# A change to a kernel

A Trainium2 kernel in raw Bass. Each change is traced through the code before it is run; then its result is given, and at the end why.

## The inputs

From the reference program:

~~~python
D_MODEL = 1024
BATCH = 1
SEQ = 512
DEPTH = 2
MIX_WIDTH = D_MODEL
CONV_WIDTH = MIX_WIDTH // 2
CONV_GROUPS = 8
CONV_K = 3
RET_HEADS = 4
RET_WIDTH = MIX_WIDTH - CONV_WIDTH
RET_HEAD_DIM = RET_WIDTH // RET_HEADS
CHUNK = 128
D_FF = 4 * D_MODEL
ROPE_BASE = 10000.0
EPS = 1e-6
N_MOD = 6
IN_SIZES = (CONV_WIDTH, CONV_WIDTH, CONV_WIDTH, RET_WIDTH, RET_WIDTH, RET_WIDTH, RET_WIDTH)
IN_COLS = sum(IN_SIZES)
IN_SPLITS = [int(s) for s in np.cumsum(IN_SIZES)[:-1]]
kernel_name = "hybrid_shortconv_retention_adaln_trunk"
_drawn_inputs = setup_inputs
def setup_inputs(seed: int = 0) -> dict:
    key = jax.random.key(seed)
    ks = jax.random.split(key, 14)
    f32 = jnp.float32
    x = jax.random.normal(ks[0], (BATCH, SEQ, D_MODEL), f32)
    c = jax.random.normal(ks[1], (BATCH, D_MODEL), f32)
    norm1_g = 1.0 + 0.05 * jax.random.normal(ks[2], (DEPTH, D_MODEL), f32)
    w_in = jax.random.normal(ks[3], (DEPTH, D_MODEL, IN_COLS), f32) * D_MODEL ** -0.5
    conv_w = jax.random.normal(ks[4], (DEPTH, CONV_K, CONV_WIDTH), f32) * CONV_K ** -0.5
    ret_norm_g = 1.0 + 0.05 * jax.random.normal(ks[5], (DEPTH, RET_WIDTH), f32)
    w_out = jax.random.normal(ks[6], (DEPTH, MIX_WIDTH, D_MODEL), f32) * MIX_WIDTH ** -0.5
    norm2_g = 1.0 + 0.05 * jax.random.normal(ks[7], (DEPTH, D_MODEL), f32)
    w_up = jax.random.normal(ks[8], (DEPTH, D_MODEL, D_FF), f32) * D_MODEL ** -0.5
    w_down = jax.random.normal(ks[9], (DEPTH, D_FF, D_MODEL), f32) * D_FF ** -0.5
    w_ada = jax.random.normal(ks[10], (DEPTH, D_MODEL, N_MOD * D_MODEL), f32) * (0.5 * D_MODEL ** -0.5)
    b_ada = 0.02 * jax.random.normal(ks[11], (DEPTH, N_MOD * D_MODEL), f32)
    final_g = 1.0 + 0.05 * jax.random.normal(ks[12], (D_MODEL,), f32)
    return {"x": x, "c": c, "norm1_g": norm1_g, "w_in": w_in, "conv_w": conv_w,
            "ret_norm_g": ret_norm_g, "w_out": w_out, "norm2_g": norm2_g,
            "w_up": w_up, "w_down": w_down, "w_ada": w_ada, "b_ada": b_ada,
            "final_g": final_g}
def setup_inputs(seed=0):
    import zlib
    import numpy as np
    out = dict(_drawn_inputs(seed))
    spreads = {}
    factors = {'ret_norm_g': 5.365}
    for name, (base, spread) in spreads.items():
        noise = np.random.default_rng([zlib.crc32(name.encode()), seed]).standard_normal(out[name].shape)
        drawn = base * np.exp(spread * noise) if base else spread * noise
        out[name] = __import__('jax').numpy.asarray(drawn.astype(out[name].dtype))
    for name, factor in factors.items():
        out[name] = (out[name] * factor).astype(out[name].dtype)
    return out
~~~

## The kernel

This version passes the check below. Parts that the changes do not touch are left out, as marked.

~~~python
from contextlib import ExitStack
import concourse.bass as bass
from concourse import mybir
P = 128
D = 1024
T = 512
DEPTH = 2
KT = D // P
HEADS = 4
EPS = 1e-6
SLOTS = 4
UNITS = 100
STEPS = UNITS // SLOTS
MODS = 6 * KT
TOKEN_TILES = T // P
HALVES = (slice(0, T // 2), slice(T // 2, T))
# ... lines 17 to 24 left out
PAIRS = 13
# ... lines 26 to 28 left out
U_PLAIN, U_PAIR, U_LAST = 40, 48, 96
EA_QK, EA_HEAD, EA_UP, EA_PAIR = 0, 8, 16, 22
EA = EA_PAIR + 3 * PAIRS
ED_HEAD, ED_OUT, ED_DOWN = 0, 8, 20
ED_LAST = ED_DOWN + 7 * KT
ED = ED_LAST + 2 * KT
XS_H, XS_Y, XS_H2, XS_U = 0, 16, 24, 40
XS = 72
# ... lines 37 to 44 left out
def trunk(nc, xT, c_cols, weights, ada, params, bias, final_g, identity, tables, outT, out_rows):
    with ExitStack() as ctx:
# ... lines 47 to 107 left out
        w_raw = sb("w_raw", [P, SLOTS, D])
# ... lines 109 to 145 left out
        buf_a = sb("buf_a", [P, 2, T])
# ... lines 147 to 152 left out
        ps = ctx.enter_context(nc.psum_tensor("ps", [P, 8, T], F32))
# ... lines 154 to 158 left out
        QK_BANK = (4, 5, 2, 3)
        LAST_BANK = ((0, 1, 2, 3, 6, 7, 0, 1), (2, 3, 6, 7, 2, 3, 6, 7))
        S1, S2, S3, S4 = range(4)
        T1, T2, T3, T4 = range(4)
        C11, M7, C12, C21 = range(4)
        s_one, u4 = c_act[:, T:2 * T], c_act[:, 0:T]
        D11, D7, D12, D21 = 4, 5, 6, 7
# ... lines 166 to 192 left out
        evac_act = sem("evac_act")
# ... lines 194 to 202 left out
        pair_ps = sem("pair_ps")
        pair_copied = sem("pair_copied")
        c2_added = sem("c2_added")
        s_raw, s_hi_done, s_split = sem("s_raw"), sem("s_hi_done"), sem("s_split")
        t_raw, t_hi_done, t_split = sem("t_raw"), sem("t_hi_done"), sem("t_split")
        down_ps, down_copied, down_step = sem("down_ps"), sem("down_copied"), sem("down_step")
        down_raw_free = sem("down_raw_free")
        ds_raw, ds_hi_done, ds_split = sem("ds_raw"), sem("ds_hi_done"), sem("ds_split")
        vt_raw, vt_hi_done, vt_split = sem("vt_raw"), sem("vt_hi_done"), sem("vt_split")
# ... lines 212 to 229 left out
        def below(value, limit, size=1):
            if isinstance(value, int):
                return value
            return nc.s_assert_within(value, 0, limit - size,
                                      skip_runtime_bounds_check_because="under If(l < DEPTH - 1) or If(h < HEADS - 1)")
        @block.sync
        def _(sp):
            def load_weight(l, step, j, free=True, also=None):
                u = l * UNITS + step * SLOTS + (SLOTS + j)
                if also is not None:
                    sp.wait_ge(*also)
                    if j:
                        sp.sem_inc(down_raw_free, 1)
                if free:
                    sp.wait_ge(w_lo_done, u + 1)
                sp.dma_start(w_raw[:, j, :], weights[bass.ds(below(u, DEPTH * UNITS), 1), :, :].rearrange("a p n -> p (a n)")
                             ).then_inc(w_in[j], 16)
            def load_ada(b, slot, since):
                sp.wait_ge(ada_done, b + (SLOTS - since + 1))
                sp.dma_start(ada_raw[:, slot, :],
                             ada[bass.ds(below(b + FIRST_MODS, DEPTH * MODS), 1), :, :].rearrange("a p n -> p (a n)")
                             ).then_inc(ada_in[slot], 16)
# ... lines 252 to 260 stand in the diff
                        load_ada(b + a, a % since, since)
            sp.dma_start(c_col[:, 0, :], c_cols).then_inc(c_in, 16)
            sp.dma_start(ident[:], identity).then_inc(c_in, 16)
            def load_x(i):
                sp.dma_start(x[:, 4 * i:4 * i + 4, :], xT[:, 4 * i:4 * i + 4, :]
                             ).then_inc(x_in[i], 16)
            def load_shift(k):
# ... lines 268 to 283 left out
            for l in range(DEPTH):
# ... lines 285 to 294 left out
                at = slice(0, HEADS * T)
                sp.dma_start(tab[:, at], tables[:, at]).then_inc(decay_in, 16)
                load_step(l, 1, 4, b0 + 4)
                load_step(l, 2, 4, b0 + 8)
                with sp.Fori(0, HEADS) as i:
                    load_step(l, i + 3, 2, b0 + i * 2 + 12, since=2)
# ... lines 301 to 309 left out
                load_step(l, 8, 0, 0)
                load_step(l, 9, 0, 0)
                load_step(l, 10, 0, 0)
                for j in range(2):
                    load_ada(b0 + (30 + j), j, 2)
                with sp.Fori(0, 3) as i:
                    for q in range(4):
                        def rows():
                            if l < DEPTH - 1:
                                for a in range(2):
                                    load_ada(b0 + i * 6 + (32 + 2 * q + a), a, 2)
                        load_step(l, i * 4 + (11 + q), 0, 0, summed=i * 16 + (l * 4 * PAIRS + 4 * q + 4),
                                  down=i * 16 + (4 * q + 8) if l == DEPTH - 1 and q % 2 == 0 else None)
                        if q < 2:
                            rows()
                        if q == 2:
                            with sp.If(i < 2):
                                rows()
                load_step(l, 23, 0, 0, summed=(l + 1) * 4 * PAIRS, down=56 if l == DEPTH - 1 else None)
                if l < DEPTH - 1:
                    load_step(l, 24, 0, 0)
            for i in range(2):
                sp.wait_ge(out_ready, i + 1)
# ... lines 333 to 341 left out
        def _(pe):
            def three(bank, j, k, hi, lo, first, last, at=WHOLE, high=w_hi, low=w_lo):
                out, hi, lo = ps[:, bank, at], hi[:, at], lo[:, at]
# ... lines 345 to 348 left out
            def unit(u, j, bank, hi, lo, k0=0, first=True, last=True, high=w_hi, low=w_lo):
# ... lines 350 to 430 left out
            def down(u, u_split, evac, group):
                pe.wait_ge(xs_lo, u_split)
                for j in (2, 3):
                    pe.wait_ge(w_lo_done, u + (j + SLOTS + 1))
                    if j == 2:
                        pe.wait_ge(evac_dve, evac)
# ... lines 437 to 441 left out
            def last_mean(n, part, added):
# ... lines 443 to 447 left out
                for t in PART_TILES[part]:
                    mm = nc.tensor.matmul(ps[:, STAT, t:t + 1], buf_a[:, 1, t * P:(t + 1) * P], mean_d[:],
                                          start=False, stop=True, skip_group_check=True)
                mm.then_inc(stat_ps, 1)
            def down_half(j, half, evac, n, added, last):
                for m in (2 * j, 2 * j + 1):
                    bank = LAST_BANK[half][m]
                    if half == 0 and m >= 4:
                        pe.wait_ge(evac_dve, evac + (0 if m < 6 else m - 5))
                    if half:
                        pe.wait_ge(evac_dve, evac + (m + 3 if m < 4 else m + 5))
                    for k in range(CHUNK):
                        mm = three(bank, j, CHUNK * (m % 2) + k, u_hi[:, CHUNK + k, :], u_lo[:, CHUNK + k, :],
                                   k == 0, k == CHUNK - 1, HALVES[half])
                        if half and m == 1 and k == 1:
                            if last:
                                last_mean(n, 0, added + KT - 1)
                            else:
                                mean_squares(n, 0, added + KT)
                    if half and m == 2:
                        spread(n, 0)
                    if half and m % 2:
# ... lines 470 to 476 stand in the diff
                        wh, wl = w_high[:, k * P:(k + 1) * P], w_low[:, k * P:(k + 1) * P]
                        nc.tensor.matmul(out, wh, high(k), start=first and k == 0, stop=False, skip_group_check=True)
                        nc.tensor.matmul(out, wh, low(k), start=False, stop=False, skip_group_check=True)
                        mm = nc.tensor.matmul(out, wl, high(k), start=False, stop=k == 3, skip_group_check=True)
                    return mm
                def raw(bank, j, part, k0, half, first=False):
                    cols = slice(part * T, (part + 1) * T)
                    return product(bank, w_hi[:, j, cols], w_lo[:, j, cols], lambda k: h_hi[:, k0 + k, HALVES[half]],
                                   lambda k: h_lo[:, k0 + k, HALVES[half]], first)
                def mixed(bank, w_high, w_low, t, first=False):
                    return product(bank, w_high, w_low, lambda k: t_hi[:, t, k, :], lambda k: t_lo[:, t, k, :], first)
                pe.wait_ge(evac_act, evac)
                pe.wait_ge(c2_added, l * (2 * PAIRS) + p * 2 + 4)
                pe.wait_ge(w_lo_done, u + (SLOTS + 1))
                raw(C11, 0, 0, 0, 0, first=True).then_inc(pair_ps, 1)
# ... lines 492 to 501 stand in the diff
                mixed(C21, w_hi[:, 1, T:2 * T], w_lo[:, 1, T:2 * T], T4).then_inc(pair_ps, 1)
                pe.wait_ge(s_split, l * (4 * PAIRS) + p * 4 + 4)
                pe.wait_ge(pair_copied, l * (4 * PAIRS) + p * 4 + 4)
                product(C12, s_hi[:, S4, :], s_lo[:, S4, :], lambda k: h_hi[:, 4 + k, HALVES[1]],
                        lambda k: h_lo[:, 4 + k, HALVES[1]]).then_inc(pe_unit, 2)
            def down_pair(u, u_split, evac, group, i, c):
                def product(bank, w_high, w_low, high, low, first=False):
                    for m in range(2):
                        out = ps[:, bank, HALVES[m]]
                        for k in range(2):
                            at = slice((2 * m + k) * P, (2 * m + k + 1) * P)
# ... lines 513 to 521 left out
                def raw(bank, j, part, b, first=False):
                    cols = slice(part * T, (part + 1) * T)
                    return product(bank, w_hi[:, j, cols], w_lo[:, j, cols], *block(b), first=first)
                def mixed(bank, w_high, w_low, t, first=False):
                    return product(bank, w_high, w_low, lambda k: vt_hi[:, t, k, :], lambda k: vt_low(t)[:, k, :], first)
                def summed(count):
                    pe.wait_ge(ds_split, i * 16 + 2 * (4 * c + count))
                def copied(count):
                    pe.wait_ge(down_copied, i * 6 + (3 * c + count - 3))
                pe.wait_ge(xs_lo, u_split)
                pe.wait_ge(evac_dve, evac)
                pe.wait_ge(w_lo_done, u + (2 + SLOTS + 1))
                raw(D11, 2, 0, B11, first=True).then_inc(down_ps, 1)
# ... lines 535 to 539 left out
                mixed(D12, s_hi[:, S2, :], s_lo[:, S2, :], T2).then_inc(down_ps, 1)
                raw(D11, 2, 1, B21).then_inc(down_ps, 1)
                summed(3)
                copied(2)
                mixed(D12, s_hi[:, S1, :], s_lo[:, S1, :], T1).then_inc(down_ps, 1)
                pe.wait_ge(w_lo_done, u + (3 + SLOTS + 1))
                mixed(D21, w_hi[:, 3, T:2 * T], w_lo[:, 3, T:2 * T], T4).then_inc(down_ps, 1)
                summed(4)
                copied(3)
                product(D12, s_hi[:, S4, :], s_lo[:, S4, :], *block(B22)).then_inc(pe_unit, 2)
# ... lines 550 to 600 left out
            for l in range(DEPTH):
                u0, ea, ed, xs = l * UNITS, l * EA, l * ED, l * XS
                for j in range(2 * SLOTS):
                    if j in (2, 3):
                        pe.wait_ge(v_centered, l * TOKEN_TILES + j)
                    elif j >= SLOTS:
                        pe.wait_ge(evac_act, ea + (EA_QK + j - SLOTS + 1))
# ... lines 608 to 610 left out
                with pe.Fori(0, HEADS) as h:
                    uh = u0 + h * SLOTS + U_HEAD
                    pe.wait_ge(evac_act, ea + h * 2 + (EA_HEAD - 1))
# ... lines 614 to 630 left out
                    pe.wait_ge(evac_act, ea + h * 2 + EA_HEAD)
# ... lines 632 to 667 left out
                first_step(u0 + U_UP, xs + XS_H2, n, added + SQ_MIX)
                for j in range(2):
                    pe.wait_ge(evac_act, ea + (EA_UP + j + 1))
                    unit(u0 + (U_PLAIN + j), j, j, h_hi, h_lo)
                down(u0 + U_PLAIN, xs + (XS_U + CHUNK), ed + (2 + ED_DOWN), 0)
                pair(u0 + (U_PLAIN + 4), l, 0, ea + EA_PAIR)
                down(u0 + (U_PLAIN + 4), xs + (XS_U + CHUNK), ed + (2 + ED_DOWN + 4), 0)
# ... lines 675 to 681 stand in the diff
                            down_pair(u, u_split, evac, 1 - q // 2, i, q // 2 + 1)
                        else:
                            down(u, u_split, evac, 1 - q // 2)
                n, added = l * 2 + 2, l * SQ + SQ_MIX
                pe.wait_ge(evac_act, ea + EA)
                pe.wait_ge(c2_added, l * (2 * PAIRS) + (2 * PAIRS + 4))
                pe.wait_ge(xs_lo, xs + (XS_U + 32))
# ... lines 689 to 709 left out
        def _(act):
            def split_hi(l, step, j, cols=slice(0, D)):
# ... lines 712 to 714 left out
                nc.scalar.copy(w_hi[:, j, cols], w_raw[:, j, cols]).then_inc(w_hi_done, 1)
            def pe_has(l, u):
                act.wait_ge(pe_unit, l * UNITS + u + (SLOTS + 1))
# ... lines 718 to 732 left out
            def square(added, s, xk, at=WHOLE):
                act.wait_ge(ssum_added, added + s + 1)
                nc.scalar.activation(buf_a[:, s % 2, at], xk, ACT.Square).then_inc(sq_ready, 1)
# ... lines 736 to 768 left out
            for m in range(KT):
# ... lines 770 to 773 left out
                if m == 3:
                    for i in range(2):
                        act.wait_ge(c_ps, i + 1)
                        nc.scalar.copy(c_act[:, HALVES_D[i]], ps[:, 6 + i, :]).then_inc(c_ready, 1)
            def first_split(j):
                act.wait_ge(w_in[j], 16)
                nc.scalar.copy(w_hi[:, j, :], w_raw[:, j, :]).then_inc(w_hi_done, 1)
# ... lines 781 to 808 left out
            for l in range(DEPTH):
                for j in range(SLOTS):
                    if j < 2 or l > 0:
# ... lines 812 to 817 left out
                        nc.scalar.copy((w_hi if l else v_hi)[:, j, :], w_raw[:, j, :]).then_inc(w_hi_done, 1)
                    else:
                        split_hi(l, 0, j)
                if l > 0:
                    act.wait_ge(evac_dve, l * ED + 2)
                    for i in range(2):
                        nc.scalar.copy(ps[:, 6 + i, :], c_act[:, HALVES_D[i]]).then_inc(c_ready, 1)
                for i in range(2):
                    for j in range(SLOTS):
                        bank = QK_BANK[j]
# ... lines 828 to 831 left out
                        nc.scalar.copy(buf_a[:, j % 2, :], ps[:, bank, :]).then_inc(evac_act, 1)
# ... lines 833 to 835 left out
                def v_high(h, n):
                    act.wait_ge(v_centered, l * TOKEN_TILES + (TOKEN_TILES + 1))
                    act.wait_ge(o_ps, n + 1)
                    nc.scalar.copy(vc_hi[:], v_tok[:, bass.ds(h, 1), :].rearrange("p a t -> p (a t)")).then_inc(vc_hi_done, 1)
                act.wait_ge(ada_done, l * ADAS + (SLOTS + EARLY))
                v_high(0, l * HEADS)
                with act.Fori(0, HEADS) as h:
# ... lines 843 to 845 left out
                    nc.scalar.copy(gr[:], ps[:, 0, :]).then_inc(evac_act, 1)
                    for jt in range(TOKEN_TILES):
                        act.wait_ge(s_ready, l * 16 + h * 4 + (jt + 1))
                        decayed = slice(S_AT[jt], S_AT[jt] + T - jt * P)
                        nc.scalar.copy(sT_hi[:, decayed], s_T[:, decayed]).then_inc(sT_hi_done, 1)
                    split_hi(l, h + 3, 0)
                    pe_has(l, h * 4 + (U_HEAD + 1))
                    nc.scalar.copy(cc, ps[:, 1, :]).then_inc(evac_act, 1)
# ... lines 854 to 856 left out
                    nc.scalar.activation(buf_a[:, 0, :], ps[:, O, :], ACT.Square).then_inc(osq_ready, 1)
                    act.wait_ge(osq_ready, n + 1)
                    nc.scalar.copy(osq_hi[:], buf_a[:, 0, :]).then_inc(osq_hi_done, 1)
# ... lines 860 to 863 left out
                    nc.scalar.activation(buf_a[:, 1, :], ps[:, STAT, :], ACT.Sqrt, bias=eps[:, 0:1]).then_inc(std_ready, 1)
# ... lines 865 to 867 left out
                    nc.scalar.copy(y_hi[:, bass.ds(h * 2, 1), :].rearrange("p a t -> p (a t)"), conv).then_inc(xs_hi, 1)
# ... lines 869 to 883 left out
                def relu(tile, bank, j):
                    pe_has(l, j)
                    nc.scalar.activation(buf_a[:, tile % 2, :], ps[:, bank, :], ACT.Relu).then_inc(evac_act, 1)
                def u_square(tile, base, evac):
                    act.wait_ge(evac_act, l * EA + evac)
                    act.wait_ge(xs_lo, l * XS + base + (XS_U + tile - (3 if l == DEPTH - 1 and tile >= 4 else 1)))
                    nc.scalar.activation(u_full(l, tile), buf_a[:, tile % 2, :], ACT.Square).then_inc(rsq_ready, 1)
                def u_high(tile, base, slot):
                    act.wait_ge(rsq_ready, l * 32 + base + (tile + 1))
                    nc.scalar.copy(u_hi[:, slot, :], u_full(l, tile)).then_inc(xs_hi, 1)
                def t_high(t):
                    act.wait_ge(t_raw, l * 5 + 5)
                    nc.scalar.copy(t_hi[:, t, :, :], t_full[:, t, :, :]).then_inc(t_hi_done, 1)
                def s_high(p, at, index):
                    act.wait_ge(s_raw, l * (4 * PAIRS) + p * 4 + index)
                    nc.scalar.copy(s_hi[:, at, :], s_full[:, at, :]).then_inc(s_hi_done, 1)
# ... lines 900 to 914 left out
                def pair_step(i, q):
                    p, step = i * 4 + q, i * 4 + (10 + q)
                    evac = i * 12 + (EA_PAIR + 3 * q)
                    tile = 2 * q + 6
                    def pair_has(count):
                        act.wait_ge(pair_ps, l * (6 * PAIRS) + i * 24 + (6 * q + count))
                    pair_has(1)
                    nc.scalar.copy(ps[:, C12, HALVES[0]], ps[:, C11, HALVES[0]]).then_inc(pair_copied, 1)
                    pair_has(2)
                    nc.scalar.copy(buf_a[:, 1, HALVES[0]], ps[:, M7, HALVES[0]]).then_inc(pair_copied, 1)
                    pair_has(3)
                    nc.scalar.copy(ps[:, C21, HALVES[0]], ps[:, C12, HALVES[0]]).then_inc(pair_copied, 1)
                    pair_has(4)
                    nc.scalar.activation(buf_a[:, 0, HALVES[0]], ps[:, C11, HALVES[0]], ACT.Relu).then_inc(evac_act, 1)
                    pair_has(5)
                    nc.scalar.copy(buf_a[:, 1, HALVES[1]], ps[:, C12, HALVES[0]]).then_inc(pair_copied, 1)
                    split_hi(l, step, 3)
                    def next_high(*which):
                        for at, index in which:
                            s_high(p + 1, at, index)
# ... lines 935 to 940 left out
                    nc.scalar.activation(buf_a[:, 0, HALVES[1]], ps[:, C12, HALVES[0]], ACT.Relu
                                         ).then_inc(evac_act, 1)
                    split_hi(l, step + 1, 0)
                    u_square(tile, i * 8, evac + 2)
                    act.wait_ge(c2_added, l * (2 * PAIRS) + i * 8 + (2 * q + 6))
                    nc.scalar.activation(buf_a[:, 1, :], buf_a[:, 1, :], ACT.Relu).then_inc(evac_act, 1)
# ... lines 947 to 956 left out
                def both_step(i, q):
                    p, step = i * 4 + q, i * 4 + (10 + q)
                    evac = i * 12 + (EA_PAIR + 3 * q)
                    tile = 2 * q + 6
                    plain, c = q % 2, q // 2
                    def pair_has(count):
                        act.wait_ge(pair_ps, l * (6 * PAIRS) + i * 24 + (6 * q + count))
                    def pair_done():
                        pe_has(l, i * 16 + (U_PAIR + 4 * q - 3))
                    def down_has(count):
                        act.wait_ge(down_ps, i * 12 + (6 * c + count))
                    def sum_high(p, at):
                        made, source = {S3: (2, s_full[:, S3, :]), S2: (3, s_full[:, S2, :]), S1: (4, s_one),
                                        S4: (4, w_raw[:, 1, 0:T])}[at]
                        act.wait_ge(s_raw, l * (4 * PAIRS) + p * 4 + made)
                        nc.scalar.copy(s_hi[:, at, :], source).then_inc(s_hi_done, 1)
                    def down_sum_high(at):
                        made, source = {S3: (2, s_full[:, S3, :]), S2: (3, s_full[:, S2, :]), S1: (3, s_one),
                                        S4: (4, w_raw[:, 3, 0:T])}[at]
                        act.wait_ge(ds_raw, i * 8 + (4 * c + made))
                        nc.scalar.copy(s_hi[:, at, :], source).then_inc(ds_hi_done, 1)
                    def next_high(*which):
                        if q < 4:
                            for at in which:
                                sum_high(p + 1, at)
                        else:
# ... lines 983 to 1057 stand in the diff
                    with act.Fori(0, 3) as i:
                        for q in range(1, 5):
                            pair_step(i, q)
                else:
                    both_step(0, 0)
# ... lines 1063 to 1070 stand in the diff
                    nc.scalar.copy(v_all_hi[:, j, :], w_raw[:, j, :]).then_inc(w_hi_done, 1)
                split_hi(l, 23, 3)
                if l < DEPTH - 1:
                    pe_has(l, U_LAST - 3)
                    act.wait_ge(ada_done, ADAS + SLOTS)
                    v_split(0)
                    v_split(1)
# ... lines 1078 to 1084 left out
                def last_square(part, m):
# ... lines 1086 to 1089 left out
                    nc.scalar.activation(buf_a[:, m % 2, at], x[:, m, at], ACT.Square).then_inc(sq_ready, 1)
# ... lines 1091 to 1117 left out
        def _(dve):
# ... lines 1119 to 1122 left out
            def pe_has(l, u):
                dve.wait_ge(pe_unit, l * UNITS + u + (SLOTS + 1))
            def reduce_ada(use, slot, j, pair, by=c_act[:]):
                dve.wait_ge(ada_in[slot], use * 16 + 16)
                if j == 0:
                    dve.wait_ge(mod_added, pair + KT)
# ... lines 1129 to 1131 left out
            def add_bias(pair, col):
                dve.wait_ge(ada_done, pair * 2 + (SLOTS + 2))
# ... lines 1134 to 1136 left out
            def early_ada(l, b):
                pair = l * (MODS // 2) + b // 2
# ... lines 1139 to 1322 left out
            for l in range(DEPTH):
# ... lines 1324 to 1431 left out
                def u_low(tile, base, slot):
                    xs_low(l, base + (XS_U + tile), u_lo[:, slot, :], u_full(l, tile), u_hi[:, slot, :])
# ... lines 1434 to 1470 left out
                def s_seen(p, count):
                    dve.wait_ge(s_raw, l * (4 * PAIRS) + p * 4 + count)
# ... lines 1473 to 1520 left out
                def pair_step(i, q):
                    p, step = i * 4 + q, i * 4 + (10 + q)
                    tile = 2 * q + 6
                    def pair_has(count):
                        dve.wait_ge(pair_ps, l * (6 * PAIRS) + i * 24 + (6 * q + count))
# ... lines 1526 to 1539 left out
                    def next_low():
                        s_low(p + 1, S3, 1)
                        s_seen(p + 1, 4)
                        s_low(p + 1, S1, 2)
                        s_low(p + 1, S2, 3)
                    pair_has(6)
                    dve.wait_ge(pair_copied, l * (4 * PAIRS) + i * 16 + (4 * q + 4))
                    nc.vector.tensor_tensor(buf_a[:, 1, HALVES[0]], buf_a[:, 1, HALVES[0]], ps[:, C21, HALVES[0]],
                                            ALU.add).then_inc(c2_added, 1)
                    nc.vector.tensor_tensor(buf_a[:, 1, HALVES[1]], buf_a[:, 1, HALVES[1]], ps[:, M7, HALVES[0]],
                                            ALU.add).then_inc(c2_added, 1)
# ... lines 1551 to 1565 left out
                def both_step(i, q):
                    p, step = i * 4 + q, i * 4 + (10 + q)
                    tile = 2 * q + 6
                    plain, c = q % 2, q // 2
                    def sum_low(p, at):
                        split, made, source = {S3: (1, 3, s_full[:, S3, :]), S2: (2, 4, s_full[:, S2, :]),
                                               S1: (3, 4, s_one), S4: (4, 4, w_raw[:, 1, 0:T])}[at]
                        dve.wait_ge(s_raw, l * (4 * PAIRS) + p * 4 + made)
                        dve.wait_ge(s_hi_done, l * (4 * PAIRS) + p * 4 + split)
                        nc.vector.tensor_tensor(s_lo[:, at, :], source, s_hi[:, at, :].bitcast(F32), ALU.subtract
                                                ).then_inc(s_split, 1)
                    def down_sum_low(at):
                        split, made, source = {S3: (1, 3, s_full[:, S3, :]), S2: (2, 4, s_full[:, S2, :]),
                                               S1: (3, 4, s_one), S4: (4, 4, w_raw[:, 3, 0:T])}[at]
                        dve.wait_ge(ds_raw, i * 8 + (4 * c + made))
                        dve.wait_ge(ds_hi_done, i * 8 + (4 * c + split - 4))
                        nc.vector.tensor_tensor(s_lo[:, at, :], source, s_hi[:, at, :].bitcast(F32), ALU.subtract
                                                ).then_inc(ds_split, 2)
                    def next_low(*which):
                        if q < 4:
                            for at in which:
                                sum_low(p + 1, at)
                        else:
                            with dve.If(i < 2):
                                for at in which:
                                    sum_low(p + 1, at)
                    def adds():
                        dve.wait_ge(pair_ps, l * (6 * PAIRS) + i * 24 + (6 * q + 6))
                        dve.wait_ge(pair_copied, l * (4 * PAIRS) + i * 16 + (4 * q + 4))
                        nc.vector.tensor_tensor(buf_a[:, 1, HALVES[0]], buf_a[:, 1, HALVES[0]], ps[:, C21, HALVES[0]],
                                                ALU.add).then_inc(c2_added, 1)
                        nc.vector.tensor_tensor(buf_a[:, 1, HALVES[1]], buf_a[:, 1, HALVES[1]], ps[:, M7, HALVES[0]],
                                                ALU.add).then_inc(c2_added, 1)
                    def gated(m, source, at, done):
                        nc.vector.scalar_tensor_tensor(out=x[:, m, at], in0=source, scalar=mod[:, M_GATE2 + m:M_GATE2 + m + 1],
                                                       in1=x[:, m, at], op0=ALU.mult, op1=ALU.add).then_inc(done, 1)
# ... lines 1602 to 1614 left out
                    def down_first():
                        down_has(4)
                        for m in range(2):
                            gated(4 + m, ps[:, D11, HALVES[m]], HALVES[0], evac_dve)
                    def down_rest():
                        down_has(6)
                        for m in range(2):
                            stepped(m + 1)
                            gated(6 + m, ps[:, D21, HALVES[m]], HALVES[0], down_step)
                        dve.wait_ge(down_copied, i * 6 + 3 * c)
                        for m in range(2):
                            gated(6 + m, u4[:, HALVES[m]], HALVES[1], down_step)
                        pe_has(l, i * 16 + (U_PAIR + 4 * q - 1))
                        for m in range(2):
                            gated(4 + m, ps[:, D12, HALVES[m]], HALVES[1], evac_dve)
                    def vt_lows():
                        for n, t in enumerate((T3, T1, T2, T4)):
                            dve.wait_ge(vt_hi_done, i * 8 + (4 * c + n + 1))
                            nc.vector.tensor_tensor(vt_low(t), vt_full(t), vt_hi[:, t, :, :].bitcast(F32), ALU.subtract
# ... lines 1634 to 1662 stand in the diff
                        gate_pair(15, M_GATE2 + 6)
                        adds()
                        next_low(S3, S2, S1)
# ... lines 1666 to 1675 stand in the diff
                    with dve.Fori(0, 3) as i:
                        for q in range(1, 5):
                            pair_step(i, q)
                else:
                    both_step(0, 0)
                    with dve.Fori(0, 3) as i:
                        for q in range(1, 5):
# ... lines 1683 to 1725 left out
        def _(pool):
# ... lines 1727 to 1730 left out
            def add_square(n, added, s, slot, at=WHOLE):
# ... lines 1732 to 1734 left out
                nc.gpsimd.tensor_tensor(ssum[:, at], ssum[:, at], buf_a[:, slot, at], ALU.add).then_inc(ssum_added, 1)
            pool.sem_inc(ds_raw, 4)
# ... lines 1737 to 1752 left out
            for l in range(DEPTH):
# ... lines 1754 to 1758 left out
                for j in range(2 * SLOTS):
                    a, b = buf_a[:, j % 2, :], buf_b[:, j % 2, :]
                    pool.wait_ge(evac_act, l * EA + (EA_QK + j + 1))
# ... lines 1762 to 1773 left out
                def s_sum(p, count, at, one, other, op):
                    if count:
                        pool.wait_ge(s_raw, l * (4 * PAIRS) + p * 4 + (4 + count))
                    nc.gpsimd.tensor_tensor(s_full[:, at, :], one, other, op).then_inc(s_raw, 1)
                def next_sums(i, q):
                    p, step = i * 4 + q, i * 4 + (11 + q)
                    def pair_has(count):
                        pool.wait_ge(pair_ps, l * (6 * PAIRS) + i * 24 + (6 * q + count))
# ... lines 1782 to 1790 left out
                    pool.wait_ge(pe_unit, l * UNITS + i * 16 + (U_PAIR + 4 * q - 3) + (SLOTS + 1))
                    s_sum(p, 3, S4, a12, s_full[:, S2, :], ALU.subtract)
                def in_turn(j, done, count, s3_free, s2_free, s1_free):
# ... lines 1794 to 1796 left out
                    nc.gpsimd.tensor_tensor(s_one, a21, a22, ALU.add).then_inc(done, 1)
                    s3_free()
                    nc.gpsimd.tensor_tensor(s_full[:, S3, :], a11, a21, ALU.subtract).then_inc(done, 1)
                    s2_free()
                    pool.wait_ge(done, count + 2)
                    nc.gpsimd.tensor_tensor(s_full[:, S2, :], a22, s_full[:, S3, :], ALU.subtract).then_inc(done, 1)
                    pool.wait_ge(done, count + 3)
                    nc.gpsimd.tensor_tensor(a21, a12, s_full[:, S2, :], ALU.subtract).then_inc(done, 1)
# ... lines 1805 to 1807 left out
                def pair_has(i, q, count):
                    pool.wait_ge(pair_ps, l * (6 * PAIRS) + i * 24 + (6 * q + count))
                def s_lows(i, q, count):
                    pool.wait_ge(s_split, l * (4 * PAIRS) + i * 16 + (4 * q + count))
# ... lines 1812 to 1820 left out
                def sums_after_down(i, q):
# ... lines 1822 to 1825 left out
                    in_turn(0, s_raw, l * (4 * PAIRS) + i * 16 + (4 * q + 4), lambda: down_has(2),
                            lambda: down_has(3), lambda: pool.wait_ge(ds_split, i * 16 + 2 * (4 * c + 3)))
                def vt_sums(i, q):
# ... lines 1829 to 1831 left out
                    done, count = vt_raw, i * 8 + 4 * c
                    first, second = u_first[:], buf_b[:]
                    nc.gpsimd.tensor_tensor(vt_full(T3), second[:, :, HALVES[1]], first[:, :, HALVES[1]], ALU.subtract
                                            ).then_inc(done, 1)
                    nc.gpsimd.tensor_tensor(vt_full(T1), first[:, :, HALVES[1]], first[:, :, HALVES[0]], ALU.subtract
                                            ).then_inc(done, 1)
# ... lines 1838 to 1880 left out
    half = P // 2
# ... lines 1882 to 1891 left out
def weight_stream(w_in, w_out, w_up, w_down):
    import numpy as np
    units = []
    for l in range(DEPTH):
# ... lines 1896 to 1904 left out
        up, down = columns(w_up[l]), columns(w_down[l])
# ... lines 1906 to 1952 left out
~~~

## The check

Each version is built for the chip and then run in the instruction-level simulator with its race detector on. The run must end, and the outputs must be finite and agree with the reference within bounds. A version can fail by a data race, a semaphore race, a deadlock, NaN or inf, wrong values, a read of memory that it has not written, or a refusal by the build. The simulator fills memory that was never written with NaN and refuses most reads of bytes that still belong to an earlier tile.

## Change 1, to the kernel above

~~~diff
--- before.py
+++ after.py
@@ -252,9 +252,11 @@
             def load_step(l, step, adas, b, since=SLOTS, summed=None, down=None):
                 also = [None] * SLOTS
                 if summed is not None:
-                    also[0] = (s_split if l == DEPTH - 1 else s_raw), summed
+                    also[0] = s_raw, summed
+                    if l == DEPTH - 1:
+                        also[1] = s_split, summed
                 if down is not None:
-                    also[2] = ds_split, down
+                    also[3] = ds_split, down
                 for j in range(SLOTS):
                     load_weight(l, step, j, also=also[j])
                     for a in range(j * adas // SLOTS, (j + 1) * adas // SLOTS):
@@ -470,7 +472,7 @@
                         mm.then_inc(pe_unit, 1)
                     else:
                         mm.then_inc(pe_half, 1)
-            def pair(u, l, p, evac):
+            def pair(u, l, p, evac, ordered=False):
                 def product(bank, w_high, w_low, high, low, first=False):
                     out = ps[:, bank, HALVES[0]]
                     for k in range(4):
@@ -492,10 +494,12 @@
                 pe.wait_ge(t_split, l * 4 + 4)
                 pe.wait_ge(s_split, l * (4 * PAIRS) + p * 4 + 1)
                 mixed(M7, s_hi[:, S3, :], s_lo[:, S3, :], T3, first=True).then_inc(pair_ps, 1)
-                pe.wait_ge(s_split, l * (4 * PAIRS) + p * 4 + 3)
+                pe.wait_ge(s_split, l * (4 * PAIRS) + p * 4 + (2 if ordered else 3))
                 pe.wait_ge(pair_copied, l * (4 * PAIRS) + p * 4 + 1)
                 mixed(C12, s_hi[:, S2, :], s_lo[:, S2, :], T2).then_inc(pair_ps, 1)
                 raw(C11, 0, 1, 4, 0).then_inc(pair_ps, 1)
+                if ordered:
+                    pe.wait_ge(s_split, l * (4 * PAIRS) + p * 4 + 3)
                 pe.wait_ge(pair_copied, l * (4 * PAIRS) + p * 4 + 3)
                 mixed(C12, s_hi[:, S1, :], s_lo[:, S1, :], T1).then_inc(pair_ps, 1)
                 pe.wait_ge(w_lo_done, u + (SLOTS + 2))
@@ -675,7 +679,7 @@
                 with pe.Fori(0, 3) as i:
                     for q in range(4):
                         u = u0 + i * 16 + (U_PAIR + 4 * q)
-                        pair(u, l, i * 4 + (q + 1), ea + i * 12 + (EA_PAIR + 3 * q + 3))
+                        pair(u, l, i * 4 + (q + 1), ea + i * 12 + (EA_PAIR + 3 * q + 3), l == DEPTH - 1)
                         u_split = xs + i * 8 + (XS_U + 8 + 4 * (q // 2))
                         evac = ed + i * 16 + (2 + ED_DOWN + 8 + 4 * q)
                         if l == DEPTH - 1 and q % 2:
@@ -983,75 +987,79 @@
                             with act.If(i < 2):
                                 for at in which:
                                     sum_high(p + 1, at)
-                    def before_high(k):
-                        if plain:
-                            u_high(tile - 2 + k, i * 8, (tile - 2 + k) % 8)
                     def vt_high():
                         act.wait_ge(mod_added, l * 24 + 24)
                         for t in (T3, T1, T2, T4):
                             act.wait_ge(vt_raw, i * 8 + (4 * c + 4))
                             nc.scalar.copy(vt_hi[:, t, :, :], vt_full(t)).then_inc(vt_hi_done, 1)
-                    before_high(0)
-                    pair_has(1)
-                    nc.scalar.copy(ps[:, C12, HALVES[0]], ps[:, C11, HALVES[0]]).then_inc(pair_copied, 1)
-                    before_high(1)
-                    pair_has(2)
-                    nc.scalar.copy(buf_a[:, 1, HALVES[0]], ps[:, M7, HALVES[0]]).then_inc(pair_copied, 1)
+                    def relu_into(half, bank):
+                        nc.scalar.activation(buf_a[:, 0, HALVES[half]], ps[:, bank, HALVES[0]], ACT.Relu
+                                             ).then_inc(evac_act, 1)
+                    def row_relu():
+                        act.wait_ge(c2_added, l * (2 * PAIRS) + i * 8 + (2 * q + 6))
+                        nc.scalar.activation(buf_a[:, 1, :], buf_a[:, 1, :], ACT.Relu).then_inc(evac_act, 1)
+                    def copy(out, source, done):
+                        nc.scalar.copy(out, source).then_inc(done, 1)
+                    next_cols = slice(T, D) if q < 4 else slice(0, D)
                     if plain:
                         sum_high(p, S4)
+                        u_high(tile - 2, i * 8, (tile - 2) % 8)
+                    pair_has(1)
+                    copy(ps[:, C12, HALVES[0]], ps[:, C11, HALVES[0]], pair_copied)
+                    if plain:
+                        u_high(tile - 1, i * 8, (tile - 1) % 8)
+                    pair_has(2)
+                    copy(buf_a[:, 1, HALVES[0]], ps[:, M7, HALVES[0]], pair_copied)
                     pair_has(3)
-                    nc.scalar.copy(ps[:, C21, HALVES[0]], ps[:, C12, HALVES[0]]).then_inc(pair_copied, 1)
+                    copy(ps[:, C21, HALVES[0]], ps[:, C12, HALVES[0]], pair_copied)
                     if plain:
                         split_hi(l, step, 2)
-                    if not plain and q:
+                    elif q:
                         down_sum_high(S3)
                     pair_has(4)
-                    nc.scalar.activation(buf_a[:, 0, HALVES[0]], ps[:, C11, HALVES[0]], ACT.Relu).then_inc(evac_act, 1)
+                    relu_into(0, C11)
                     if not plain and q:
                         down_sum_high(S2)
                     pair_has(5)
-                    nc.scalar.copy(buf_a[:, 1, HALVES[1]], ps[:, C12, HALVES[0]]).then_inc(pair_copied, 1)
-                    if not plain and q:
+                    copy(buf_a[:, 1, HALVES[1]], ps[:, C12, HALVES[0]], pair_copied)
+                    if plain:
+                        vt_high()
+                    elif q:
                         down_sum_high(S1)
                     split_hi(l, step, 3, slice(T, D) if not plain and q else slice(0, D))
+                    pair_done()
+                    relu_into(1, C12)
                     if plain or not q:
+                        u_square(tile, i * 8, evac + 2)
                         next_high(S3, S2, S1)
-                    pair_done()
-                    nc.scalar.activation(buf_a[:, 0, HALVES[1]], ps[:, C12, HALVES[0]], ACT.Relu).then_inc(evac_act, 1)
-                    def row_relu():
-                        act.wait_ge(c2_added, l * (2 * PAIRS) + i * 8 + (2 * q + 6))
-                        nc.scalar.activation(buf_a[:, 1, :], buf_a[:, 1, :], ACT.Relu).then_inc(evac_act, 1)
-                    next_cols = slice(T, D) if q < 4 else slice(0, D)
-                    if plain or not q:
+                        row_relu()
                         split_hi(l, step + 1, 0)
-                        if plain:
-                            act.wait_ge(vt_raw, i * 8 + (4 * c + 4))
-                        u_square(tile, i * 8, evac + 2)
-                        row_relu()
+                        u_square(tile + 1, i * 8, evac + 3)
                         split_hi(l, step + 1, 1, next_cols)
-                        u_square(tile + 1, i * 8, evac + 3)
                         if plain:
                             u_high(tile, i * 8, tile % 8)
+                            u_high(tile + 1, i * 8, tile % 8 + 1)
                             next_high(S4)
-                            u_high(tile + 1, i * 8, tile % 8 + 1)
-                            vt_high()
                             split_hi(l, step + 1, 2)
                     else:
                         down_sum_high(S4)
                         down_has(1)
                         act.wait_ge(mod_added, l * 24 + 24)
-                        nc.scalar.copy(ps[:, D12, :], ps[:, D11, :]).then_inc(down_copied, 1)
+                        copy(ps[:, D12, :], ps[:, D11, :], down_copied)
                         u_square(tile, i * 8, evac + 2)
                         row_relu()
                         down_has(3)
-                        nc.scalar.copy(ps[:, D21, :], ps[:, D12, :]).then_inc(down_copied, 1)
+                        copy(ps[:, D21, :], ps[:, D12, :], down_copied)
                         split_hi(l, step + 1, 0)
                         next_high(S3)
                         down_has(5)
-                        nc.scalar.copy(u4, ps[:, D12, :]).then_inc(down_copied, 1)
+                        copy(u4, ps[:, D12, :], down_copied)
                         u_square(tile + 1, i * 8, evac + 3)
-                        next_high(S2)
-                        next_high(S1)
+                        next_high(S2, S1)
+                        if q == 4:
+                            with act.If(i > 1):
+                                u_high(30, 0, 30 % 8)
+                                u_high(31, 0, 31 % 8)
                         split_hi(l, step + 1, 1, next_cols)
                 if l < DEPTH - 1:
                     pair_step(0, 0)
@@ -1063,8 +1071,6 @@
                     with act.Fori(0, 3) as i:
                         for q in range(1, 5):
                             both_step(i, q)
-                    u_high(30, 0, 30 % 8)
-                    u_high(31, 0, 31 % 8)
                     split_hi(l, 23, 2)
                 def v_split(j):
                     act.wait_ge(w_in[j], (l * STEPS + 24) * 16 + 32)
@@ -1634,29 +1640,32 @@
                                                     ).then_inc(vt_split, 1)
                     next_cols = slice(T, D) if q < 4 else slice(0, D)
                     if plain:
+                        adds()
+                        vt_lows()
                         split_lo(l, step, 3)
-                        adds()
                         next_low(S3, S2, S1)
                         split_lo(l, step + 1, 0)
                         split_lo(l, step + 1, 1, next_cols)
                         u_low(tile, i * 8, tile % 8)
+                        u_low(tile + 1, i * 8, tile % 8 + 1)
                         next_low(S4)
-                        u_low(tile + 1, i * 8, tile % 8 + 1)
-                        vt_lows()
                         split_lo(l, step + 1, 2)
                         return
                     residuals(i * 16 + (U_PAIR - 8 + 4 * q), 0)
                     if q:
                         for at in (S3, S2, S1):
                             down_sum_low(at)
+                        adds()
                         split_lo(l, step, 3, slice(T, D))
-                        adds()
                         down_sum_low(S4)
                         down_both()
+                        down_first()
                         split_lo(l, step + 1, 0)
-                        down_first()
                         next_low(S3, S2, S1)
                         split_lo(l, step + 1, 1, next_cols)
+                        next_low(S4)
+                        u_low(tile, i * 8, tile % 8)
+                        u_low(tile + 1, i * 8, tile % 8 + 1)
                         down_rest()
                     else:
                         split_lo(l, step, 3)
@@ -1666,10 +1675,10 @@
                         split_lo(l, step + 1, 0)
                         split_lo(l, step + 1, 1, next_cols)
                         dve.wait_ge(mod_added, l * 24 + 24)
+                        next_low(S4)
                         residuals(U_PAIR - 4, 1)
-                    u_low(tile, i * 8, tile % 8)
-                    u_low(tile + 1, i * 8, tile % 8 + 1)
-                    next_low(S4)
+                        u_low(tile, i * 8, tile % 8)
+                        u_low(tile + 1, i * 8, tile % 8 + 1)
                     split_lo(l, step + 1, 2)
                 if l < DEPTH - 1:
                     pair_step(0, 0)
~~~

### Trace

1. The hunks, in order.
 - `load_step`: slot 0 now waits `s_raw`. In the last layer slot 1 waits `s_split`, and the `ds_split` wait moves from slot 2 to slot 3. Touches `w_raw` and `down_raw_free`.
 - `pair(..., ordered)`: the wait before S2 drops from 3 to 2, and a wait for 3 is added before S1.
 - The PE call passes `l == DEPTH - 1`.
 - ACT `both_step`: reordered. `vt_high` moves before `pair_done`, `u_high(tile+1)` before S4, and `u_high(30/31)` into an `If(i > 1)`.
 - ACT tail: the two `u_high` calls are removed.
 - DVE plain and down branches: `vt_lows` moves early, `adds` before slot 3, and S4 and `u_low` before `down_rest`.
 - DVE `q == 0`: S4 goes before the residuals.

2. Numbering. `load_weight` uses `u = l*UNITS + step*SLOTS + (SLOTS + j)` and waits `w_lo_done >= u + 1`. PE waits `u + (SLOTS + 1)` for a unit u, so the load waits for the low split of the unit now in that slot. `load_step(l, 11+p)` therefore replaces step 11+p, which pair p uses (`U_PAIR = 48` is step 12, p = 1). `both_step` for p has `step = 10+p`. In the same offset convention (compare `v_split`), it splits slot 3 of step 11+p and slots 0, 1, 2 of step 12+p.

3. Slot 0: is `s_raw` enough? `summed = l*52 + 4p + 4` means that all four up sums exist. The sums read a11 and a12 (`raw(C11, 0, 0..)`, `raw(C11, 0, 1..)`: slot 0) and a21 and a22 (slot 1). After the fourth sum nothing reads raw slot 0 for a sum, and `w_lo_done` covers its own split. Slot 0 closes.

4. Slot 1: S4 lives in `w_raw[:, 1, 0:T]` (`S4: (4, w_raw[:, 1, 0:T])`), read by `sum_high` and `sum_low`. `s_split >= 4p+4` comes after `sum_low(S4)`, which itself waits for `s_hi_done`. Slot 1 closes.

5. Slot 3: S4 of the down sums lives in `w_raw[:, 3, 0:T]`. `ds_split` counts by 2 from an apparent base of 8. For c = 1, i = 0 it is full at 16, and `down` at q = 2 is 0 + 8 + 8 = 16. At step 23 it is 56 = 32 + 24. Slot 3 closes.

6. Slot 2: what now holds its load until Pool has read it? `in_turn` serves the up and the down sums. With j = 2, a11 and a12 are the two halves of slot 2 (`raw(D11, 2, 0, B11)`, `raw(D11, 2, 1, B21)`), and a21 is slot 3's first half. Its fourth instruction is `tensor_tensor(a21, a12, s_full[:, S2, :], ALU.subtract)`, so slot 2 is read until the last down sum. The line unpacking a11 to a22 is left out, but these uses fix the layout.
 Take p = 2 (i = 0, q = 2), `load_step(1, 13)`. SP's waits before the slot 2 DMA are now:
 - `s_raw >= 52 + 12`;
 - `w_lo_done` for slots 0, 1 and 2 of step 13;
 - `s_split >= 52 + 12`.
 The `ds_split >= 16` wait stands after the slot 2 `dma_start`.

7. Can any of those imply the down sums of p = 2? The low split of slot 2 of step 13 is `split_lo(l, step + 1, 2)`, the last line of DVE's plain `both_step` for p = 1. `s_split` 64 comes from `next_low(S4)` in that same body. ACT's `split_hi(l, step + 1, 2)` is likewise the end of its p = 1 body. The first `ds_raw` consumers, `down_sum_high(S3)` and `down_sum_low(S3)`, are in the p = 2 bodies. So no printed wait on DVE or ACT before slot 2's split covers `ds_raw`.

8. Could Pool order supply it through `vt_raw`? The down sums reuse `s_full` S3 and S2 and `s_one`, which hold pair 2's up sums until those are split. They must therefore follow those splits, and DVE does the splits after `vt_lows` in the p = 1 body. If Pool put the down sums before `vt_sums`, ACT's `vt_high` (now ahead of `next_high(S3, S2, S1)`) would wait on sums that wait on it: a deadlock. If Pool puts them after, `vt_raw` says nothing about them. The Pool call lines are left out, but neither order makes the slot 2 load safe.

9. Timing agrees. The down sums can begin about when pair 2's third split is done. They are four dependent Pool instructions on 512 fp32 columns; the Trainium skill's GPSIMD page gives 4497 ns for a two-input add at N = 2048, so each costs roughly a microsecond. SP may start the slot 2 DMA six DVE instructions after the same splits. No printed wait joins this write to Pool's reads. Finding: `w_raw[:, 2, :]` is overwritten by step 14's unit while Pool may still read a11 and a12 of step 13.

10. `down_raw_free`: `if j: sp.sem_inc(down_raw_free, 1)` meant "the `ds_split` wait passed", since only slot 2 had a nonzero j with `also`. It was raised 7 times in the last layer (q = 0 and 2 over three trips, plus step 23). Now `also[1]` raises it too: 13 more, so 20. By the end of i = 0, q = 0 it is 2 instead of 1. No hunk rescales a waiter, and no waiter is printed; a wait on it, if one exists among the lines left out, may pass too early. If there is such a wait, this can only loosen its order, and then it points the same way.

11. `ordered`: is S2 really at `s_split` 2? In the last layer the order is `next_low(S3, S2, S1)` with `sum_low` mapping S2 to split 2 and S1 to 3. For p = 0, and for the `both_step(0, 0)` to p = 1 hand-over, the call with p = 0 keeps `ordered=False`, while p = 1 comes from `next_low` in `both_step(0, 0)`, through `sum_low`. This closes.

12. DVE's `u_low(tile + 1)` before `down_rest`: it needs ACT's `u_high(tile - 1)` of the next body, after `pair_has(1)`. PE reaches that `pair_ps` after `down_pair`, whose printed waits are `ds_split`, `down_copied` and weights, none from `down_rest`. The pair uses banks 0 to 3 and D11 to D21 use 4 to 7. For i = 2, q = 4 there is no next body, and `act.If(i > 1)` supplies `u_high(30)` and `u_high(31)` before DVE needs them. Slots 6 and 7 belong to group 1, last used by p = 10, while p = 12 uses group 0. No cycle in the printed lines.

13. Weighing. The strongest fault is the slot 2 load in step 6, reached first at p = 2 of the last layer: a DMA write to `w_raw[:, 2, :]` with nothing printed ordering it after Pool's down sums. The stray `down_raw_free` increments come next, and a deadlock through `vt_high` is the lesser alternative. The forecast is a data race.

Verdict before the run: it fails with a data race (chance of passing: 9 in 100).

### Result

The version failed with a data race.

~~~text
RaceCondition: Single-core race (core 0)
READ(w_raw) without proper synchronization with prior op WRITE(w_raw) that updates w_in2 to 640, but this READ only waited on w_in2 >= 624. The prior op is SDMA packets on HWDGE queue of SP (qSPDynamicHW) engines 0,1,2,3,4,5,6,7,8,9,10,11,12,13,14,15 (#262 on engine 0).
Prior Instruction I-850 :  SP DMACopy out=[dt.float32@w_raw_set+2048:[[4096, 128], [1, 1024]], R64[SP_bcreg0_lo:SP_bcreg0_hi]] in=[dt.float32@weights_set:R[SP_tmp_848][[1024, 128], [1, 1024]], R64[SP_bcreg0_lo:SP_bcreg0_hi]] queue=qSPDynamicHW mode=Copy oob_is_err=True cce_op=AluOpType.bypass single_packet=False ant_dge_precooked=True  update:S[w_in2]+=16
Current Instruction I-10480 :  PL TensorTensor wait:S[pair_ps]>=R[Pool_tmp_10477] out=[dt.float32@s_full_84_set+1024:[[2048, 128], [1, 512]]] in=[dt.float32@w_raw_set+2048:[[4096, 128], [1, 512]], dt.float32@w_raw_set+3072:[[4096, 128], [1, 512]]] op=AluOpType.subtract  update:S[ds_raw]++1
~~~

## Trying a fix

Step 6 found it: `w_in2` 640 is SP's step-14 write; Pool's down-sum read of slot 2 waited 624, step 13. `also[3] = ds_split, down` set it off. Slot 2 needs that wait, which also covers slot 3. Step 10's extra `down_raw_free` increments are the accompanying slip.

~~~diff
--- before.py
+++ after.py
@@ -239,5 +239,5 @@
                 if also is not None:
                     sp.wait_ge(*also)
-                    if j:
+                    if j == 2:
                         sp.sem_inc(down_raw_free, 1)
                 if free:
@@ -257,5 +257,5 @@
                         also[1] = s_split, summed
                 if down is not None:
-                    also[3] = ds_split, down
+                    also[2] = ds_split, down
                 for j in range(SLOTS):
                     load_weight(l, step, j, also=also[j])
~~~

A full `ds_split` follows all four down sums and their low splits, so Pool has finished with slots 2 and 3 before SP loads either. `down_raw_free` returns to seven increments with its old meaning. Slots 0 and 1 keep their new waits. No cycle shows: the down splits need no slot 2 of the next step. The remaining risk is a second fault among the reordered `vt_high`, `u_high` and `u_low` calls, whose storage and Pool counterparts are partly left out. Chance of passing: 66 in 100.

The patched version failed with a data race.

~~~text
RaceCondition: Single-core race (core 0)
WRITE(s_hi_82) without proper synchronization with prior op READ(s_hi_82) which is DVE instruction #1015, but this WRITE is only synchronized with DVE instructions through #1013.
Prior Instruction I-9599 : DVE TensorTensor out=[dt.float32r@s_lo_83_set+1536:[[2048, 128], [1, 512]]] in=[dt.float32@w_raw_set+3072:[[4096, 128], [1, 512]], dt.float32@s_hi_82_set+1536:[[2048, 128], [1, 512]]] op=AluOpType.subtract  update:S[ds_split]+=2
Current Instruction I-7357 : ACT TensorCopy wait:S[s_raw]>=R[Activation_tmp_7347] out=[dt.float32r@s_hi_82_set+1536:[[2048, 128], [1, 512]]] in=[dt.float32@w_raw_set+1024:[[4096, 128], [1, 512]]]  update:S[s_hi_done]++1
~~~

### A second try, on top of the first

The first fault is gone; another one that it hid now shows. DVE's `down_sum_low(S4)` reads `s_hi` S4 beside `w_raw` 3072, slot 3, while ACT's next write of `s_hi` S4 takes `w_raw` 1024, slot 1: `sum_high(p, S4)` in the plain body. The change moved that call from behind `pair_has(2)` to the front of the body, before any PE count. `down_pair` waits `summed(4)` and then reads S4 in its last `product`; the next pair's first `pair_ps` increment follows both. So `sum_high(p, S4)` must follow `pair_has(1)`. That place also covers `next_low(S4)`, which now overwrites `s_lo` S4 before the `pe_has` in `down_rest`: its `s_hi_done` wait then implies that PE has finished with S4.

~~~diff
--- before.py
+++ after.py
@@ -1003,9 +1003,9 @@
                     next_cols = slice(T, D) if q < 4 else slice(0, D)
                     if plain:
-                        sum_high(p, S4)
                         u_high(tile - 2, i * 8, (tile - 2) % 8)
                     pair_has(1)
                     copy(ps[:, C12, HALVES[0]], ps[:, C11, HALVES[0]], pair_copied)
                     if plain:
+                        sum_high(p, S4)
                         u_high(tile - 1, i * 8, (tile - 1) % 8)
                     pair_has(2)
~~~

After `pair_has(1)` both the DVE read and the PE reads of S4 are ordered before ACT's write. The first raw product of a pair needs no S4, so the new place makes no cycle, and S4 stays the fourth `s_hi_done` increment. DVE still meets S4 before `u_low(tile + 1)`. Further faults may lie in the early `u_low` and `vt_lows` calls, whose storage is partly left out. Chance of passing: 70 in 100.

The patched version passed the check.

The run reports neither race any more. The `down_raw_free` hunk rests on no printed waiter, and the patched version was not run on a chip. "Slot 2 needs that wait" is false: with `w_lo_done`, a full `ds_raw` would cover every printed reader of slot 2, so the first patch orders that load more than the fault needs. "So `sum_high(p, S4)` must follow `pair_has(1)`" is false too: a `pe_unit` wait on `down_pair` before it would serve.

## Why change 1 failed

A buffer may be reloaded only after its last reader. By the Trainium skill's DMA page the DMA engines wait on no semaphore, and any wait happens on the issuing sequencer before dispatch; before the change, SP's wait from `also[2] = ds_split, down` stood before slot 2's DMA and so put it after Pool's sums. A chip could sum the next weights (not run).

The second rule: a tile may be overwritten only after every engine's last read; the old place behind `pair_has(2)` ensured that.

The trace in hindsight. The forecast was right. Step 6 decided it.

Step 2's claim that `both_step` for p splits "slots 0, 1, 2 of step 12+p" is false for ACT's even bodies: they leave slot 2 to the next body's `split_hi(l, step, 2)`, or after the last trip to `split_hi(l, 23, 2)`. Step 7 uses the odd body p = 1 and is not affected.

Step 9's "four dependent Pool instructions" is false: the second sum, `a11, a21`, does not use the first's result.

Step 12's "printed waits are `ds_split`, `down_copied` and weights, none from `down_rest`" is false: `down_pair` also waits on `xs_lo` and `evac_dve`, and `down_rest` raises `evac_dve`. Its no-cycle finding survives, since the patched version keeps that order and passed.

The trace missed `sum_high(p, S4)` moved ahead of `pair_has(1)`, which the second run showed to be a race of its own.

Step 10's extra increments are gone in the patched version. Step 8 rested on left-out Pool calls; no deadlock appeared.

To carry over. When a wait that guards a buffer's reload moves to a later DMA in the same queue, list every remaining reader of the earlier buffer, Pool's sums included, and check that some wait still before that DMA covers their completion, directly or through another engine's wait. Do the same for a write that moves ahead of a wait on another engine.
